# A change to a kernel

A Trainium2 kernel in Tile. Each change is traced through the code before it is run; then its result is given, and at the end why.

## The inputs

From the reference program:

~~~python
D_MODEL = 1024
BATCH = 1
SEQ = 1024
DEPTH = 1
GRID_W = 64
FN_GROUPS = 4
FN_GROUP_DIM = 64
FN_WIDTH = FN_GROUPS * FN_GROUP_DIM
NA_HEADS = 8
NA_HEAD_DIM = 64
NA_WIDTH = NA_HEADS * NA_HEAD_DIM
NA_KR_MAX = 8
NA_KC = 16
NA_QC = 16
NA_KCB = 2 * NA_KC
NA_NCB = GRID_W // NA_QC
NEG_INF = -1e30
SSM_GROUPS = 16
SSM_GROUP_DIM = 16
SSM_WIDTH = SSM_GROUPS * SSM_GROUP_DIM
SSM_STATE = 64
DT_MIN = 1e-3
DT_MAX = 1e-1
N_BRANCH = 3
D_FF = 4 * D_MODEL
D_IN = FN_WIDTH + 3 * NA_WIDTH + SSM_WIDTH + N_BRANCH * D_MODEL
RMS_EPS = 1e-6
kernel_name = 'hybrid_fnet_natten_s5_encoder'
_drawn_inputs = setup_inputs
def setup_inputs(seed: int = 0) -> dict:
    key = jax.random.key(seed)
    ks = jax.random.split(key, 24)
    L = DEPTH
    def nrm(i, shape, scale):
        return scale * jax.random.normal(ks[i], shape, jnp.float32)
    n_idx = jnp.arange(SSM_STATE, dtype=jnp.float32)
    shp_a = (L, 2, SSM_GROUPS, SSM_STATE)
    return {
        'x': nrm(0, (BATCH, SEQ, D_MODEL), 1.0),
        'g_mix': 1.0 + nrm(1, (L, D_MODEL), 0.01),
        'w_in': nrm(2, (L, D_MODEL, D_IN), D_MODEL ** -0.5),
        'na_rpb': nrm(3, (L, NA_HEADS, 2 * NA_KR_MAX - 1, 2 * NA_KC - 1), 0.02),
        'ssm_a_re': -0.5 + nrm(4, shp_a, 0.01),
        'ssm_a_im': math.pi * n_idx + nrm(5, shp_a, 0.01),
        'ssm_log_dt': jax.random.uniform(ks[6], (L, 2, SSM_GROUPS), jnp.float32,
                                         math.log(DT_MIN), math.log(DT_MAX)),
        'ssm_b_re': nrm(7, (L, 2, SSM_GROUPS, SSM_STATE, SSM_GROUP_DIM), (2 * SSM_GROUP_DIM) ** -0.5),
        'ssm_b_im': nrm(8, (L, 2, SSM_GROUPS, SSM_STATE, SSM_GROUP_DIM), (2 * SSM_GROUP_DIM) ** -0.5),
        'ssm_c_re': nrm(9, (L, 2, SSM_GROUPS, SSM_GROUP_DIM, SSM_STATE), 2 ** -0.5),
        'ssm_c_im': nrm(10, (L, 2, SSM_GROUPS, SSM_GROUP_DIM, SSM_STATE), 2 ** -0.5),
        'ssm_d': nrm(11, (L, SSM_WIDTH), 1.0),
        'w_glu': nrm(12, (L, SSM_WIDTH, SSM_WIDTH), SSM_WIDTH ** -0.5),
        'w_br_fn': nrm(13, (L, FN_WIDTH, D_MODEL), FN_WIDTH ** -0.5),
        'w_br_na': nrm(14, (L, NA_WIDTH, D_MODEL), NA_WIDTH ** -0.5),
        'w_br_ssm': nrm(15, (L, SSM_WIDTH, D_MODEL), SSM_WIDTH ** -0.5),
        'w_out': nrm(16, (L, D_MODEL, D_MODEL), D_MODEL ** -0.5),
        'g_ffn': 1.0 + nrm(17, (L, D_MODEL), 0.01),
        'w_up': nrm(18, (L, D_MODEL, D_FF), D_MODEL ** -0.5),
        'w_down': nrm(19, (L, D_FF, D_MODEL), D_FF ** -0.5),
        'g_final': 1.0 + nrm(20, (D_MODEL,), 0.01),
    }
def setup_inputs(seed=0):
    import zlib
    import numpy as np
    out = dict(_drawn_inputs(seed))
    spreads = {}
    factors = {'g_mix': 8.0, 'na_rpb': 29.078, 'ssm_a_re': 64.0, 'g_ffn': 33.291, 'g_final': 35.121}
    for name, (base, spread) in spreads.items():
        noise = np.random.default_rng([zlib.crc32(name.encode()), seed]).standard_normal(out[name].shape)
        drawn = base * np.exp(spread * noise) if base else spread * noise
        out[name] = __import__('jax').numpy.asarray(drawn.astype(out[name].dtype))
    for name, factor in factors.items():
        out[name] = (out[name] * factor).astype(out[name].dtype)
    return out
~~~

## The kernel

This version passes the check below. Parts that the changes do not touch are left out, as marked.

~~~python
import math
from contextlib import ExitStack
import numpy as np
import concourse.bass as bass
import concourse.tile as tile
from concourse import mybir
from concourse._compat import with_exitstack
F32 = mybir.dt.float32
F32R = mybir.dt.float32r
I32 = mybir.dt.int32
AF = mybir.ActivationFunctionType
ALU = mybir.AluOpType
P = 128
D = 1024
N = 1024
W = 64
H2 = 512
EPS = 1e-6
TC = 8
NK = 128
MAGIC = 12582912.0
LOG2E = 1.4426950408889634
LN2_HI = 0.693145751953125
LN2_LO = 1.42860682030941723212e-6
TWO_PI = 2.0 * math.pi
# ... lines 26 to 28 left out
EXP_C = [1.0 / math.factorial(i) for i in range(9)]
SIN_T = float(np.nextafter(np.float32(TWO_PI), np.float32(0)))
CS = (0, 8, 24, 32)
JT = (0, 1, 1, 2)
class Side:
    def __init__(self, gen, rate):
        self.gen = gen
        self.rate = rate
        self.credit = 0.0
        self.done = False
    def step(self):
        if not self.done:
            try:
                next(self.gen)
            except StopIteration:
                self.done = True
    def tick(self):
        self.credit += self.rate
        while self.credit >= 1.0 and not self.done:
            self.credit -= 1.0
            self.step()
    def finish(self):
        while not self.done:
            self.step()
class Trunk:
    def __init__(self, ctx, tc, aps):
# ... lines 55 to 57 left out
        self.sp = ctx.enter_context(tc.tile_pool(name="sp", bufs=36))
        self.wp = ctx.enter_context(tc.tile_pool(name="wp", bufs=4))
        self.mp = ctx.enter_context(tc.tile_pool(name="mp", bufs=21))
        self.cp = ctx.enter_context(tc.tile_pool(name="cp", bufs=1))
        self.tp = ctx.enter_context(tc.tile_pool(name="tp", bufs=1))
        self.pp = ctx.enter_context(tc.tile_pool(name="pp", bufs=8, space=bass.MemoryType.PSUM))
# ... lines 64 to 69 left out
        self.u_scr = self.nc.dram_tensor("u_scr", (256, 1024), F32, kind="Internal").ap()
        self.b_scr = self.nc.dram_tensor("b_scr", (8, 2, P, 1024), F32, kind="Internal").ap()
        self.y_scr = self.nc.dram_tensor("y_scr", (2, 8, 16, 8, 128), F32, kind="Internal").ap()
        self.t_scr = self.nc.dram_tensor("t_scr", (3, 8, P, 1024), F32, kind="Internal").ap()
        self.x_scr = self.nc.dram_tensor("x_scr", (8, P, 1024), F32, kind="Internal").ap()
        self.h_scr = self.nc.dram_tensor("h_scr", (16, 7, P, 512), F32, kind="Internal").ap()
        self.v_scr = self.nc.dram_tensor("v_scr", (4, W, 8, 4, P), F32, kind="Internal").ap()
    def name(self, s):
        self.n += 1
        return f"{s}_{self.n}"
    def s(self, shape, dt=F32, nm="s"):
        return self.sp.tile(shape, dt, tag="s", name=self.name(nm))
    def m(self, shape, dt=F32, nm="m"):
        return self.mp.tile(shape, dt, tag="m", name=self.name(nm))
    def c(self, shape, dt=F32, nm="c"):
        nm = self.name(nm)
        return self.cp.tile(shape, dt, tag=nm, name=nm)
    def tiny(self, shape, dt=F32, nm="t", bufs=4):
        return self.tp.tile(shape, dt, tag=nm, name=self.name(nm), bufs=bufs)
    def ps(self, shape):
        return self.pp.tile(shape, F32, tag="ps", name=self.name("ps"))
    def dma(self, out, in_):
        return self.nc.sync.dma_start(out=out, in_=in_)
    def tick(self):
        for s in list(self.sides):
            s.tick()
            if s.done:
                self.sides.remove(s)
    def side(self, gen, rate):
        s = Side(gen, rate)
        self.sides.append(s)
        return s
    def w_raw(self, i):
        if i >= len(self.wq) or i in self.wraw or i in self.wsplit:
            return
        src, shape = self.wq[i]
        t = self.wp.tile(shape, F32, tag="w", name=self.name("wr"))
        self.dma(t, src)
        self.wraw[i] = t
    def w_cut(self, i):
        if i >= len(self.wq) or i in self.wsplit:
            return
        self.w_raw(i)
        r = self.wraw.pop(i)
        shape = self.wq[i][1]
        big = shape[1] * shape[2] > 512
        hi = self.s(shape, F32R, "wh") if big else self.m(shape, F32R, "wh")
        lo = self.s(shape, F32R, "wl") if big else self.m(shape, F32R, "wl")
        self.nc.scalar.copy(hi, r)
        self.nc.vector.tensor_tensor(out=lo, in0=r, in1=hi.bitcast(F32), op=ALU.subtract)
        self.wsplit[i] = (hi, lo)
    def w_next(self, count=1, ahead=1, far=2):
        i = self.wpos
        self.wpos += count
        for j in range(i, i + count):
            self.w_cut(j)
        got = [self.wsplit.pop(j) for j in range(i, i + count)]
        self.w_ahead(ahead, far)
        return got
    def w_ahead(self, cut, raw):
        for j in range(self.wpos, self.wpos + raw):
            self.w_raw(j)
        for j in range(self.wpos, self.wpos + cut):
            self.w_cut(j)
    def mm(self, out, pairs, start=True, stop=True, more=False):
        last = len(pairs) - 1
        for i, (l, r) in enumerate(pairs):
            self.nc.tensor.matmul(out=out, lhsT=l, rhs=r, start=start and i == 0, stop=stop and i == last,
                                  skip_group_check=more)
    def mm_main(self, out, pairs, every=3):
        last = len(pairs) - 1
        for i, (l, r) in enumerate(pairs):
            self.nc.tensor.matmul(out=out, lhsT=l, rhs=r, start=i == 0, stop=i == last)
            if i % every == every - 1:
                self.tick()
    @staticmethod
    def three(lh, ll, rh, rl):
        return [(lh, rh), (lh, rl), (ll, rh)]
    def proj(self, w, act, half, blocks=False):
        wh, wl = w
        ps = self.ps([P, H2])
        pairs = []
        for k in range(8):
            rh, rl = (t[:, k % 2, :] for t in act[half][k // 2])
            if blocks:
                rh, rl = (t.rearrange("p (r j c) -> p j r c", j=4, c=16) for t in (rh, rl))
            pairs += self.three(wh[:, k, :], wl[:, k, :], rh, rl)
        self.mm_main(ps, pairs)
        return ps
    def split(self, hi, lo, src, scale=None):
        nc = self.nc
        if scale is None:
            nc.scalar.copy(hi, src)
            nc.vector.tensor_tensor(out=lo, in0=src, in1=hi.bitcast(F32), op=ALU.subtract)
        else:
            nc.scalar.mul(hi, src, scale)
            nc.vector.scalar_tensor_tensor(out=lo, in0=src, scalar=scale, in1=hi.bitcast(F32), op0=ALU.mult, op1=ALU.subtract)
    def rstd(self, ss):
        V = self.nc.vector
        y, h, t = (self.tiny([P, 1], F32, x, 4) for x in ("ry", "rh", "rt"))
        V.tensor_scalar(out=h, in0=ss, scalar1=-0.5 / D, scalar2=-0.5 * EPS, op0=ALU.mult, op1=ALU.add)
        V.tensor_scalar(out=y.bitcast(I32), in0=h.bitcast(I32), scalar1=-0.5, scalar2=519526879.0, op0=ALU.mult, op1=ALU.add)
        for _ in range(3):
            V.scalar_tensor_tensor(out=t, in0=y, scalar=h, in1=y, op0=ALU.mult, op1=ALU.mult)
            V.scalar_tensor_tensor(out=y, in0=t, scalar=1.5, in1=y, op0=ALU.add, op1=ALU.mult)
        return y
    def norm_a(self, x, h=None):
        q = self.s([P, D], F32, "h") if h is None else h
        ss = self.tiny([P, 1], F32, "ss", 4)
        self.nc.scalar.activation(q, x, AF.Square, accum_out=ss)
        h = x if h is None else h
        self.nc.vector.tensor_scalar_mul(h, x, self.rstd(ss))
        return h
    def norm_b(self, hs, act, half, k, g):
        ps = self.ps([P, H2])
        for j in range(4):
            self.nc.tensor.transpose(ps[:, P * j:P * j + P], hs[j][:, k * P:(k + 1) * P], self.ident)
        hi, lo = act[half][k // 2]
        self.split(hi[:, k % 2, :], lo[:, k % 2, :], ps, g[:, k:k + 1])
    def act_tiles(self, half, nm):
        return [(self.s([P, 2, H2], F32R, nm + "h"), self.s([P, 2, H2], F32R, nm + "l")) for _ in range(4)]
    def cmul(self, o, a, b, ta, tb, ea, eb, conj_b=False):
        M, S, A = ALU.mult, (ALU.add if conj_b else ALU.subtract), (ALU.subtract if conj_b else ALU.add)
        ea.tensor_tensor(out=ta, in0=a[0], in1=b[0], op=M)
        eb.tensor_tensor(out=tb, in0=a[1], in1=b[1], op=M)
        ea.tensor_tensor(out=o[0], in0=ta, in1=tb, op=S)
        ea.tensor_tensor(out=ta, in0=a[1], in1=b[0], op=M)
        eb.tensor_tensor(out=tb, in0=a[0], in1=b[1], op=M)
        ea.tensor_tensor(out=o[1], in0=ta, in1=tb, op=A)
    def stt(self, out, in0, scalar, in1, op0, op1, t):
        G = self.nc.gpsimd
        G.tensor_scalar(out=t, in0=in0, scalar1=scalar, scalar2=None, op0=op0)
        G.tensor_tensor(out=out, in0=t, in1=in1, op=op1)
    def exp16(self, out, x, t):
        G, V = self.nc.gpsimd, self.nc.vector
# ... lines 205 to 215 left out
    def ssm_params(self):
        nc, V, G, a = self.nc, self.nc.vector, self.nc.gpsimd, self.a
# ... lines 218 to 229 left out
        T = lambda i: pt[:, i, :]
        TT = lambda o, x, y, op: G.tensor_tensor(out=o, in0=x, in1=y, op=op)
        TS = lambda o, x, s1, s2, o1, o2: G.tensor_scalar(out=o, in0=x, scalar1=s1, scalar2=s2, op0=o1, **({} if o2 is None else {"op1": o2}))
# ... lines 233 to 327 left out
        V.tensor_tensor(out=ddiag, in0=dd.unsqueeze(2).to_broadcast([16, 16, 16]),
                        in1=self.eye16.unsqueeze(1).to_broadcast([16, 16, 16]), op=ALU.mult)
        self.ssm_dd = ddiag
        yield
    def renorm(self, c, s, t1, t2):
        V = self.nc.gpsimd
        V.tensor_tensor(out=t1, in0=c, in1=c, op=ALU.mult)
        V.tensor_tensor(out=t2, in0=s, in1=s, op=ALU.mult)
        V.tensor_tensor(out=t1, in0=t1, in1=t2, op=ALU.add)
        V.tensor_scalar(out=t1, in0=t1, scalar1=-0.5, scalar2=1.5, op0=ALU.mult, op1=ALU.add)
        V.tensor_tensor(out=c, in0=c, in1=t1, op=ALU.mult)
        V.tensor_tensor(out=s, in0=s, in1=t1, op=ALU.mult)
    def ssm_turn_a(self, q):
        V, G = self.nc.vector, self.nc.gpsimd
        sh = [P, 4, NK]
        f, n = self.m(sh, F32, "ef"), self.m(sh, F32, "en")
        tn = self.ssm_keep[:, 1, 4 * q:4 * q + 4]
        V.tensor_tensor(out=f, in0=tn.unsqueeze(2).to_broadcast(sh), in1=self.kidx.unsqueeze(1).to_broadcast(sh), op=ALU.mult)
        V.tensor_scalar(out=n, in0=f, scalar1=MAGIC, scalar2=None, op0=ALU.add)
        V.tensor_scalar(out=n, in0=n, scalar1=MAGIC, scalar2=None, op0=ALU.subtract)
        V.tensor_tensor(out=f, in0=f, in1=n, op=ALU.subtract)
        self.ssm_f.append((f, n))
    def ssm_turn_b(self, q):
        V, A = self.nc.vector, self.nc.scalar
        f, n = self.ssm_f[q]
        self.ssm_f[q] = None
        E = self.s([P, 2, 4, NK], F32, "E")
        A.activation(E[:, 1], f, AF.Sin, scale=SIN_T)
        A.activation(n, f, AF.Sin, scale=0.5 * SIN_T)
        A.activation(n, n, AF.Square)
        V.tensor_scalar(out=E[:, 0], in0=n, scalar1=-2.0, scalar2=1.0, op0=ALU.mult, op1=ALU.add)
        self.ssm_E.append(E)
    def ssm_prep(self, q):
        nc, V, G, A = self.nc, self.nc.vector, self.nc.gpsimd, self.nc.scalar
        g0 = 4 * q
        gs = slice(g0, g0 + 4)
        pa, bbar, bhat = self.ssm_pa, self.ssm_bb, self.ssm_bh
        def product(out, x, y, sh):
            t = self.m(sh, F32, "pt")
            V.tensor_tensor(out=t, in0=x[1], in1=y[1], op=ALU.mult)
            V.tensor_tensor(out=out[:, 0], in0=x[0], in1=y[0], op=ALU.mult)
            yield
            V.tensor_tensor(out=out[:, 0], in0=out[:, 0], in1=t, op=ALU.subtract)
            V.tensor_tensor(out=t, in0=x[1], in1=y[0], op=ALU.mult)
            yield
            V.tensor_tensor(out=out[:, 1], in0=x[0], in1=y[-1], op=ALU.mult)
            V.tensor_tensor(out=out[:, 1], in0=out[:, 1], in1=t, op=ALU.subtract if len(y) == 3 else ALU.add)
            yield
        U = self.m([P, 4, NK], F32, "U")
        self.dma(U, self.u_scr[64 * q:64 * q + 64].rearrange("(g c) (s k) -> (c s) g k", g=4, k=NK))
        AA = self.s([P, 2, 4, 8, 16], F32, "AA")
# ... lines 379 to 381 left out
        BB = self.s([P, 2, 4, 16, 8], F32, "BB")
# ... lines 383 to 385 left out
        AA = AA.rearrange("p i g s c -> p i g (s c)")
        bz = self.m([P, 2, 4, 64], F32, "bz")
        G.memset(bz, 0.0)
        for i in range(2):
            A.copy(bz[0:64, i, :, 0:16], bbar[0:64, i, gs, :])
            A.copy(bz[64:128, i, :, 32:48], bbar[64:128, i, gs, :])
        yield
        for _ in range(6 if q == 0 else 0):
            yield
        BT = self.s([P, 4, 2, P], F32, "BT")
        for b in range(2):
            ps = self.ps([P, 2, 2, P])
            for j in range(2):
                for i in range(2):
                    nc.tensor.transpose(ps[:, j, i, :], BB[:, i, 2 * b + j].rearrange("p c s -> p (c s)"), self.ident)
            A.copy(BT[:, 2 * b:2 * b + 2], ps)
            yield
        ps = self.ps([64, 4, P])
# ... lines 404 to 407 left out
        kt = self.m([16, 4, 16], F32, "kt")
        A.copy(kp[:, :, 7:15, :], psv[0:16])
        A.copy(kp[:, :, 0:7, :], psv[32:48, :, 0:7, :])
        A.copy(kt, psv[32:48, :, 7, :])
        yield
        V.tensor_tensor(out=kt, in0=kt, in1=self.ssm_dd[:, gs, :], op=ALU.add)
        V.tensor_tensor(out=kp[:, :, 7, :], in0=kp[:, :, 7, :], in1=kt, op=ALU.add)
        yield
        M = self.m([P, 4, P], F32, "M")
# ... lines 417 to 420 left out
    def ssm_data(self, q):
        nc, V, G, A = self.nc, self.nc.vector, self.nc.gpsimd, self.nc.scalar
        AA, BT, M, U = self.ssm_mat.pop(q)
        sh = [P, 4, NK]
        E = self.ssm_E[q]
        self.ssm_E[q] = None
        L = 4 * NK
        flat = lambda t: t.rearrange("p g k -> p (g k)")
        rz = self.m(sh, F32, "rz")
        V.tensor_tensor(out=rz, in0=self.ssm_keep[:, 0, 4 * q:4 * q + 4].unsqueeze(2).to_broadcast(sh),
                        in1=self.kmask.unsqueeze(1).to_broadcast(sh), op=ALU.mult)
# ... lines 432 to 439 left out
        V.tensor_tensor(out=ta, in0=pv[0], in1=E[:, 0], op=ALU.mult)
        V.tensor_tensor(out=tb, in0=pv[1], in1=E[:, 1], op=ALU.mult)
        yield
        V.tensor_tensor(out=tc_, in0=pv[1], in1=E[:, 0], op=ALU.mult)
        V.tensor_tensor(out=td, in0=pv[0], in1=E[:, 1], op=ALU.mult)
        yield
        V.tensor_tensor(out=ta, in0=ta, in1=tb, op=ALU.add)
        V.tensor_tensor(out=tc_, in0=tc_, in1=td, op=ALU.subtract)
# ... lines 448 to 458 left out
        V.tensor_tensor(out=ta, in0=zs[0], in1=E[:, 0], op=ALU.mult)
        V.tensor_tensor(out=tb, in0=zs[1], in1=E[:, 1], op=ALU.mult)
        yield
        V.tensor_tensor(out=td, in0=zs[1], in1=E[:, 0], op=ALU.mult)
        V.tensor_tensor(out=tc_, in0=zs[0], in1=E[:, 1], op=ALU.mult)
        yield
        V.tensor_tensor(out=ta, in0=ta, in1=tb, op=ALU.subtract)
        V.tensor_tensor(out=tc_, in0=tc_, in1=td, op=ALU.add)
        yield
        yield
        ps = self.ps(sh)
# ... lines 470 to 473 left out
        Y = self.m(sh, F32, "Y")
        A.copy(Y, ps)
        yield
        self.dma(self.y_scr[q // 2, :, :, q % 2 * 4:q % 2 * 4 + 4].rearrange("s c g k -> (s c) g k"), Y)
        self.y_done += 1
    def ssm_gelu(self, hf):
        V, G, A = self.nc.vector, self.nc.gpsimd, self.nc.scalar
# ... lines 481 to 491 left out
        V.scalar_tensor_tensor(out=t1, in0=t1, scalar=1.0 / 0.044715, in1=yT, op0=ALU.add, op1=ALU.mult)
        yield
        A.activation(t1, t1, AF.Tanh, scale=0.044715 * math.sqrt(2.0 / math.pi))
        yield
        V.scalar_tensor_tensor(out=g2, in0=t1, scalar=1.0, in1=yT, op0=ALU.add, op1=ALU.mult)
        self.g2[hf] = g2
        yield
    def ssm(self):
        self.g2, self.ssm_E, self.ssm_f, self.ssm_mat = {}, [], [], {}
        yield from self.ssm_params()
        def matrices():
            for q in range(4):
                while len(self.ssm_mat) > 1:
                    yield
                yield from self.ssm_prep(q)
        def data():
            for q in range(4):
                while q not in self.ssm_mat:
                    yield
                yield from self.ssm_data(q)
        glw = []
        def after():
            for hf in range(2):
                while self.y_done < 2 * hf + 2:
                    yield
                if hf == 1:
                    glw.append(self.m([P, 2, 2, P], F32, "glw"))
                    self.dma(glw[0], self.a["w_glu"])
                yield from self.ssm_gelu(hf)
        self.y_done = 0
        gens = [data(), matrices(), after()]
        while gens:
            for g in list(gens):
                try:
                    next(g)
                except StopIteration:
                    gens.remove(g)
            yield
        nc, V, A = self.nc, self.nc.vector, self.nc.scalar
        wh, wl = self.m([P, 2, 2, P], F32R, "glh"), self.m([P, 2, 2, P], F32R, "gll")
        self.split(wh, wl, glw.pop())
        g = []
        for hf in range(2):
            gh, gl = self.s([P, 1024], F32R, "gh"), self.s([P, 1024], F32R, "gl")
            self.split(gh, gl, self.g2[hf].rearrange("p s k -> p (s k)"), 0.5)
            g.append((gh, gl))
            yield
        for _ in range(3):
            yield
        for o in range(2):
            y3 = self.s([P, NK, 8], F32, "y3")
            for half in range(2):
                ps = self.ps([P, H2])
                pairs = []
                for k in range(2):
                    sl = slice(half * H2, half * H2 + H2)
                    pairs += self.three(wh[:, o, k, :], wl[:, o, k, :], g[k][0][:, sl], g[k][1][:, sl])
                self.mm(ps, pairs)
                tg = self.m([P, 4, NK], F32, "tg")
                A.activation(tg, ps.rearrange("p (s k) -> p s k", k=NK), AF.Tanh, scale=0.5)
                yield
                s4 = slice(4 * half, 4 * half + 4)
                V.scalar_tensor_tensor(out=y3[:, :, s4].rearrange("p k s -> p s k"), in0=tg, scalar=1.0,
                                       in1=self.g2[o][:, s4, :], op0=ALU.add, op1=ALU.mult)
                yield
            yield from self.spill(o, y3.rearrange("p k s -> p (k s)"), 0.25)
        self.spilled.add("ssm")
    def spill(self, ct, y, scale=None):
        hi, lo = self.s([P, N], F32R, "sph"), self.s([P, N], F32R, "spl")
        self.split(hi, lo, y, scale)
        yield
        self.dma(self.b_scr[ct, 0], hi.bitcast(F32))
        self.dma(self.b_scr[ct, 1], lo.bitcast(F32))
        yield
    def unspill(self, ct0, kt):
        got = []
        for k in range(kt):
            row = []
            if kt == 4:
                t = [self.s([P, N], F32R, "act") for _ in range(2)]
                for i in range(2):
                    self.dma(t[i].bitcast(F32), self.b_scr[ct0 + k, i])
                row = [tuple(x[:, H2 * half:H2 * half + H2] for x in t) for half in range(2)]
            else:
                for half in range(2):
                    t = [self.m([P, H2], F32R, "act") for _ in range(2)]
                    for i in range(2):
                        self.dma(t[i].bitcast(F32), self.b_scr[ct0 + k, i, :, H2 * half:H2 * half + H2])
                    row.append(tuple(t))
            got.append(row)
        return got
    def fft(self):
        nc, V, A, G = self.nc, self.nc.vector, self.nc.scalar, self.nc.gpsimd
        ct = self.m([P, 2, 256], F32R, "ct")
        G.dma_start(out=ct, in_=self.a["dft_c"].rearrange("i p x -> p i x"))
        cols = self.tiny([P, 4, 2], F32R, "alt", 1)
        G.dma_start(out=cols, in_=self.a["dft_n"])
        Y = [self.s([P, N], F32, "yf") for _ in range(2)]
        for par in range(2):
            tab = [[self.s([P, 2, 2, 256], F32R, "pt") for _ in range(2)] for _ in range(2)]
            for i in range(2):
                for b in range(2):
                    G.dma_start(out=tab[i][b], in_=self.a["dft_p"][par, i, b])
            yield
            for u in range(2):
                zh, zl = self.zf[u][par]
                vh, vl = self.s([P, 4, 256], F32R, "vh"), self.s([P, 4, 256], F32R, "vl")
                for b in range(2):
                    ps = self.ps([P, 2, 256])
                    for i in range(2):
                        t = slice((2 * b + i) * P, (2 * b + i + 1) * P)
                        self.mm(ps[:, i, :], self.three(zh[:, t], zl[:, t], ct[:, 0, :], ct[:, 1, :]))
                    yield
                    self.split(vh[:, 2 * b:2 * b + 2, :], vl[:, 2 * b:2 * b + 2, :], ps)
                    yield
                pa, pb = self.ps([P, H2]), self.ps([P, H2])
                for ps, cs in ((pa, 0), (pb, 1)):
                    pairs = []
                    for nt in range(4):
                        c = slice(cs * P, cs * P + P)
                        th, tl = tab[0][nt // 2][:, nt % 2, cs, :], tab[1][nt // 2][:, nt % 2, cs, :]
                        pairs += self.three(vh[:, nt, c], vl[:, nt, c], th, tl)
                    self.mm(ps[:, 0:256], pairs)
                    yield
                if par == 0:
                    pairs = []
                    for nt in range(4):
                        pairs += [(vh[:, nt, 0:P], cols[:, nt, :]), (vl[:, nt, 0:P], cols[:, nt, :])]
                    self.mm(pa[:, 256:258], pairs)
                bs = self.m([P, 256], F32, "bs")
                A.copy(bs, pb[:, 0:256])
                yield
                y = Y[u]
                if par == 0:
                    V.tensor_tensor(out=y[:, 0:H2:2], in0=pa[:, 0:256], in1=bs, op=ALU.subtract)
                    V.tensor_copy(y[:, H2:H2 + 1], pa[:, 256:257])
                    V.tensor_tensor(out=y[:, H2 + 2:N:2][:, ::-1], in0=pa[:, 1:256], in1=bs[:, 1:256], op=ALU.add)
                else:
                    V.tensor_tensor(out=y[:, 1:H2:2], in0=pa[:, 0:256], in1=bs, op=ALU.subtract)
                    V.tensor_tensor(out=y[:, H2 + 1:N:2][:, ::-1], in0=pa[:, 0:256], in1=bs, op=ALU.add)
                yield
        for u in range(2):
            yield from self.spill(6 + u, Y[u])
        self.spilled.add("fn")
    def attn_in(self, ps, half, qk, is_q):
        nc, V, A = self.nc, self.nc.vector, self.nc.scalar
        sl = slice(half * H2, half * H2 + H2)
        for h in range(2):
            own, oth = slice(64 * h, 64 * h + 64), slice(64 - 64 * h, 128 - 64 * h)
            if is_q:
                t = qk["q", h]
                A.mul(t[own, sl], ps[own], 0.125)
                V.scalar_tensor_tensor(out=t[oth, sl], in0=ps[own], scalar=0.125, in1=t[own, sl].bitcast(F32),
                                       op0=ALU.mult, op1=ALU.subtract)
            else:
                t, lo = qk["k", h], qk["kl", h]
                A.copy(t[own, sl], ps[own])
                self.dma(t[oth, sl].bitcast(F32), t[own, sl].bitcast(F32))
                V.tensor_tensor(out=lo[own, sl], in0=ps[own], in1=t[own, sl].bitcast(F32), op=ALU.subtract)
                self.dma(lo[oth, sl].bitcast(F32), lo[own, sl].bitcast(F32))
    def attn_pair(self, pr, qk):
        nc, V, A, G = self.nc, self.nc.vector, self.nc.scalar, self.nc.gpsimd
        grid = lambda t: t.rearrange("p (r c) -> p r c", c=W)
        vj, bm, st = {}, {}, {}
        OT = self.s([P, N], F32, "OT")
        OTv = grid(OT)
        units = [(h, j, half) for j in range(4) for half in range(2) for h in range(2)]
        nu = len(units)
        def load_v(i):
            h, j = i % 2, i // 2
            t = self.m([P, 4, P], F32R, "vj")
            src = self.v_scr[:, CS[j]:CS[j] + 32, 2 * pr + h].rearrange("r c g x -> r c (g x)")
            G.dma_start(out=t.rearrange("p g x -> p (g x)").bitcast(F32), in_=src)
            vj[h, j] = t
        def bias(u):
            h, j, half = units[u]
            t = self.m([P, 384], F32, "bm")
            G.dma_start(out=t, in_=self.a["rpb"][2 * pr + h, half, JT[j]])
            bm[u] = t
        def scores(u):
            h, j, half = units[u]
            c0 = H2 * half + P * j
            at = (slice(None), slice(4 * half, 4 * half + 12), slice(CS[j], CS[j] + 32))
            ps = self.ps([P, H2])
            self.mm(ps[:, 0:384], [(qk["q", h][:, c0:c0 + P], grid(qk[k, h])[at]) for k in ("k", "kl")])
            sm = self.m([P, 384], F32, "sm")
            mx = self.tiny([P, 1], F32, "mx", 4)
            V.tensor_tensor_reduce(out=sm, in0=ps[:, 0:384], in1=bm.pop(u), scale=-1.0, scalar=3.0e38,
                                   op0=ALU.add, op1=ALU.min, accum_out=mx)
            st[u] = (sm, mx)
        def power(u):
            sm, mx = st[u]
            su = self.tiny([P, 1], F32, "su", 4)
            A.activation(sm, sm, AF.Exp, bias=mx, scale=-1.0, accum_out=su)
            st[u] = (sm, su)
        def weights(u):
            sm, su = st[u]
            rc = self.tiny([P, 1], F32, "rc", 4)
            V.reciprocal(rc, su)
            if u % 2:
                A.mul(sm, sm, rc)
            else:
                V.tensor_scalar_mul(sm, sm, rc)
            st[u] = sm
        def turn(u):
            h, j, half = units[u]
            sm = st.pop(u)
            ps = self.ps([P, 3, P])
            for i in range(3):
                nc.tensor.transpose(ps[:, i, :], sm[:, i * P:(i + 1) * P], self.ident)
            st["p", u] = p = self.s([P, 2, 3, P], F32R, "p")
            self.split(p[:, 0], p[:, 1], ps)
        def values(u):
            h, j, half = units[u]
            ps = self.ps([P, 2, 2, P])
            vt = vj.pop((h, j))
            for hf in range(2):
                p = st.pop(("p", u - 2 + 2 * hf))
                for i in range(3):
                    nc.tensor.matmul(out=ps[:, hf], lhsT=vt[:, i + hf, :], rhs=p[:, :, i, :],
                                     start=i == 0, stop=i == 2)
            st["o", u] = ps
        def out(u):
            h, j, half = units[u]
            ps = st.pop(("o", u))
            hs, ot = slice(64 * h, 64 * h + 64), slice(64 * (1 - h), 64 * (1 - h) + 64)
            tmp = self.m([P, 2, P], F32, "ot")
            A.copy(tmp[hs], ps[ot, :, 0])
            V.tensor_tensor(out=tmp[hs], in0=ps[hs, :, 1], in1=tmp[hs], op=ALU.add)
            V.tensor_tensor(out=OTv[hs, :, 16 * j:16 * j + 16].rearrange("p (h r) c -> p h r c", h=2),
                            in0=ps[hs, :, 0].rearrange("p h (r c) -> p h r c", c=16), in1=tmp[hs].rearrange("p h (r c) -> p h r c", c=16), op=ALU.add)
        load_v(0)
        for i in range(4):
            bias(i)
        yield
        load_v(1)
        yield
        yield
        for _ in range(4):
            yield
        for i in range(nu + 8):
            if 0 <= i - 2 < nu:
                weights(i - 2)
            if i >= 8 and units[i - 8][2] == 1:
                out(i - 8)
            if i < nu:
                scores(i)
            if 0 <= i - 4 < nu:
                turn(i - 4)
            if i < nu:
                power(i)
            if i >= 6 and i - 6 < nu and units[i - 6][2] == 1:
                values(i - 6)
            if i + 4 < nu:
                bias(i + 4)
            if i % 2 == 1 and i // 2 + 2 < 8:
                load_v(i // 2 + 2)
            yield
        yield from self.spill(2 + pr, OT)
    def consts(self):
        nc = self.nc
        k = self.c([P, 400], F32, "konst")
        self.dma(k, self.a["konst"])
        self.gs = self.c([P, 2, 8], F32, "gs")
        self.dma(self.gs, self.a["gs"])
        self.ident = k[:, 0:P]
        self.sigma = k[:, P:P + 1]
        self.eye16 = k[0:16, 0:16]
        self.kidx = k[:, 144:272]
        self.kmask = k[:, 272:400]
    def g_row(self, nm):
        t = self.s([P, D], F32, nm)
        self.nc.gpsimd.dma_start(out=t, in_=self.a[nm].partition_broadcast(P))
        return t
    def queue(self):
        a = self.a
        wi = lambda i: (a["w_in"][i], [P, 8, P])
        q = [wi(14), wi(15)]
        q += [(a["w_v"][i], [P, 2, H2]) for i in range(4)]
        for step in self.steps:
            if step[0] == "q":
                q += [wi(2 + int(step[1])), wi(6 + int(step[1]))]
            elif step == "fn":
                q += [wi(0), wi(1)]
            elif step[0] in "tg":
                bi, d = int(step[1]), int(step[2])
                nm, br, kt, _ = self.order[bi]
                if step[0] == "t" or (bi, d) not in self.early:
                    q += [wi(16 + 8 * br + d)]
                if step[0] == "t":
                    self.early.add((bi, d))
                else:
                    q += [(a["w_br_" + nm][d], [P, kt, P])]
        q += [(a["w_out"][0, i], [P, 2, H2]) for i in range(4)]
        q += [(a["w_out"][1, i // 2][:, i % 2:i % 2 + 1, :], [P, 1, H2]) for i in range(8)]
        self.wq = q
    def run(self):
        nc, V, A, G = self.nc, self.nc.vector, self.nc.scalar, self.nc.gpsimd
        self.order = (("ssm", 2, 2, 0), ("na", 1, 4, 2), ("fn", 0, 2, 6))
        self.steps = ("t10 t11 q0 t12 q1 t13 t14 q2 t15 q3 t16 t17 fn u0 g00 g01 g02 at g03 g04 g05 g06 g07 u1 "
                      "g10 g11 g12 g13 g14 g15 u2 g16 g17 g20 g21 g22 g23 g24 g25 g26 g27").split()
        self.early = set()
        self.queue()
        self.zf, self.spilled = [], set()
        xs = []
        def load_x():
            xs.append(self.s([P, D], F32, "x"))
            t = len(xs) - 1
            self.dma(xs[t], self.a["x"][t * P:(t + 1) * P, :])
        load_x()
        self.consts()
        for _ in range(3):
            load_x()
        self.w_raw(0)
        self.w_raw(1)
        for _ in range(4):
            load_x()
        hT = []
        uts = [self.s([P, 8, NK], F32, "uT") for _ in range(2)]
        for t in range(4):
            self.norm_a(xs[t])
        self.w_cut(0)
        for half in range(2):
            hT.append(self.act_tiles(half, "hT"))
            for k in range(8):
                self.norm_b(xs[4 * half:4 * half + 4], hT, half, k, self.gs[:, 0])
                if half == 0 and k == 3:
                    self.w_cut(1)
            xs[4 * half:4 * half + 4] = [None] * 4
            if half == 0:
                ws = self.w_next(2, 0, 1)
                for t in range(4, 8):
                    self.norm_a(xs[t])
            for i in range(2):
                ps = self.proj(ws[i], hT, half)
                A.copy(uts[i][:, :, 64 * half:64 * half + 64].rearrange("p s k -> p k s"), ps.rearrange("p (k s) -> p k s", s=8))
        ssm = Side(self.ssm(), 0.4)
        del xs
        for i in range(2):
            self.dma(self.u_scr[P * i:P * i + P], uts[i].rearrange("p s k -> p (s k)"))
        del uts, ws
        wv = self.w_next(4, 1, 2)
        self.sides.append(ssm)
        for t in range(8):
            half, c0 = t // 4, (t % 4) * P
            ps = self.ps([P, H2])
            pairs = []
            for k in range(8):
                rh, rl = hT[half][k // 2]
                pairs += self.three(rh[:, k % 2, c0:c0 + P], rl[:, k % 2, c0:c0 + P], wv[k // 2][0][:, k % 2, :], wv[k // 2][1][:, k % 2, :])
            self.mm_main(ps, pairs)
            vt = self.s([P, 8, 2, 64], F32R, "vt")
            psv = ps.rearrange("p (h c) -> p h c", c=64)
            self.split(vt[:, :, 0, :], vt[:, :, 1, :], psv)
            r = 2 * (t % 2)
            self.dma(self.v_scr[r:r + 2, :, :, t // 2].rearrange("r c h x -> (r c) h x"),
                     vt.rearrange("p h i c -> p h (i c)").bitcast(F32))
        del wv, rh, rl
        heads = {}
        def qk_in(pr):
            qk = {}
            for i in range(2):
                w = self.w_next(1, 1, 2)[0]
                for h in range(2):
                    qk["qk"[i], h] = self.s([P, N], F32R, "qk")
                    if i == 1:
                        qk["kl", h] = self.s([P, N], F32R, "qk")
                for half in range(2):
                    self.attn_in(self.proj(w, hT, half, i == 0), half, qk, i == 0)
            heads[pr] = qk
        def attention():
            for pr in range(4):
                while pr not in heads:
                    yield
                yield from self.attn_pair(pr, heads.pop(pr))
        def fn_in():
            for i in range(2):
                w = self.w_next(1, 1, 2)[0]
                ps0 = self.proj(w, hT, 0)
                ps1 = self.proj(w, hT, 1)
                t1 = self.m([P, H2], F32, "ft")
                A.copy(t1, ps1)
                zh, zl = self.s([P, 2, H2], F32R, "fh"), self.s([P, 2, H2], F32R, "fl")
                for par, op in enumerate((ALU.add, ALU.subtract)):
                    z = self.m([P, H2], F32, "fz")
                    V.tensor_tensor(out=z, in0=ps0, in1=t1, op=op)
                    self.split(zh[:, par], zl[:, par], z)
                self.zf.append([(zh[:, par], zl[:, par]) for par in range(2)])
        acc = [None] * 8
        mg = [[None] * 2 for _ in range(4)]
        acts = {}
        def gate(bi, d):
            nm, br, kt, ct = self.order[bi]
            act = acts[bi]
            early = (bi, d) in self.early
            if early:
                wb, = self.w_next(1, 1, 2)
            else:
                wg, wb = self.w_next(2, 1, 2)
            if bi == 0:
                acc[d] = self.s([P, N], F32, "mg")
            for half in range(2):
                sl = slice(half * H2, half * H2 + H2)
                tg = self.m([P, H2], F32, "tg")
                if early:
                    self.dma(tg, self.t_scr[bi, d][:, sl])
                else:
                    ps = self.proj(wg, hT, half)
                    A.activation(tg, ps, AF.Tanh, scale=0.5)
                pb = self.ps([P, H2])
                pairs = []
                for k in range(kt):
                    pairs += self.three(wb[0][:, k, :], wb[1][:, k, :], *act[k][half])
                self.mm_main(pb, pairs)
                if bi == 0:
                    V.scalar_tensor_tensor(out=acc[d][:, sl], in0=tg, scalar=1.0, in1=pb, op0=ALU.add, op1=ALU.mult)
                    continue
                V.scalar_tensor_tensor(out=tg, in0=tg, scalar=1.0, in1=pb, op0=ALU.add, op1=ALU.mult)
                V.tensor_tensor(out=acc[d][:, sl], in0=acc[d][:, sl], in1=tg, op=ALU.add)
                if bi == 2:
                    for q in (2 * half, 2 * half + 1):
                        if d % 4 == 0:
                            mg[q][d // 4] = (self.s([P, 4, 256], F32R, "mh"), self.s([P, 4, 256], F32R, "ml"))
                        hi, lo = mg[q][d // 4]
                        self.split(hi[:, d % 4, :], lo[:, d % 4, :], acc[d][:, 256 * q:256 * q + 256], 0.5)
            if bi == 2:
                acc[d] = None
        def logits(bi, d):
            wg, = self.w_next(1, 1, 2)
            for half in range(2):
                ps = self.proj(wg, hT, half)
                tg = self.m([P, H2], F32, "tg")
                A.activation(tg, ps, AF.Tanh, scale=0.5)
                self.dma(self.t_scr[bi, d][:, half * H2:half * H2 + H2], tg)
        at, fft = None, None
        need = (lambda: ssm, lambda: at, lambda: fft)
        def fetch(bi):
            need[bi]().finish()
            acts[bi] = self.unspill(self.order[bi][3], self.order[bi][2])
# ... lines 931 to 955 left out
        def channels(half, k):
            ps = self.ps([P, H2])
            for j in range(4):
                nc.tensor.transpose(ps[:, P * j:P * j + P], hp[4 * half + j][:, k * P:(k + 1) * P], self.ident)
            if k < 4:
                ra[half, k] = self.s([P, 2, H2], F32, "ra")
            t = ra[half, k % 4][:, k // 4]
            raw[half][k] = t
            A.mul(t, ps, self.gs[:, 1, k:k + 1])
            return ps
        def operand(j, kk, src):
            t = self.s([P, 2, H2], F32R, "fb")
            fb[j][kk] = t
            self.split(t[:, 0], t[:, 1], src)
        ff = FeedForward(self, fb, lambda j: more_operands(j))
        x1 = [self.s([P, D], F32, "x1") for _ in range(8)]
        for c in range(2):
            wo = self.w_next(4 + 4 * c, 8 if c == 0 else 0, 8 if c == 0 else 1)
            cs = slice(c * H2, c * H2 + H2)
            for t in range(8):
                xr = self.m([P, H2], F32, "xr")
# ... lines 977 to 979 left out
                for k in range(8):
                    mh, ml = mg[t // 2][k // 4]
                    ts_ = slice((t % 2) * P, (t % 2) * P + P)
                    wh, wl = (w[:, k % 2, :] for w in wo[k // 2]) if c == 0 else (w[:, 0, :] for w in wo[k])
                    pairs += self.three(mh[:, k % 4, ts_], ml[:, k % 4, ts_], wh, wl)
# ... lines 985 to 1036 left out
class FeedForward:
    AHEAD_UP = 6
    AHEAD_SUMS = 9
    AHEAD_DOWN = 5
    RAW_DOWN = 9
    FIRST = 3
    GROUP = 4
    PAIRS = 16
    def __init__(self, trunk, fb, more_operands):
        self.t = trunk
        self.nc = trunk.nc
        self.fb = fb
        self.more_operands = more_operands
        self.wu, self.ua, self.uw, self.ub = {}, {}, {}, {}
        self.hid, self.keep = {}, {}
        self.wd, self.da, self.dops, self.banks = {}, {}, {}, {}
    def split(self, nm, src):
        t = self.t.s([P, 2, H2], F32R, nm)
        self.t.split(t[:, 0], t[:, 1], src)
        return t
    def up_load(self, c):
        if c >= self.PAIRS or c in self.wu:
            return
        self.wu[c] = []
        for i in range(2):
            r = self.t.s([P, 8, P], F32, "wu") if c == self.FIRST - 1 else self.t.wp.tile([P, 8, P], F32, tag="w", name=self.t.name("wu"))
            self.t.dma(r, self.t.a["w_up"][2 * c + i])
            self.wu[c].append(r)
    def up_block(self, c, i, h):
        return self.wu[c][i - 1][:, 4 * h - 4:4 * h, :].rearrange("p k x -> p (k x)")
    def up_sum(self, c, j):
        if j in (1, 2, 4):
            return
        a = lambda i, h: self.up_block(c, i, h)
        u = self.ua
        x, y, op = {5: lambda: (a(2, 1), a(2, 2), ALU.add), 6: lambda: (u[c, 5], a(1, 1), ALU.subtract),
                    3: lambda: (a(1, 2), u[c, 6], ALU.subtract), 7: lambda: (a(1, 1), a(2, 1), ALU.subtract)}[j]()
        u[c, j] = self.t.m([P, H2], F32, "us")
        self.nc.vector.tensor_tensor(out=u[c, j], in0=x, in1=y, op=op)
    def up_prep(self, c, j):
        src = self.up_block(c, 1 if j < 4 else 2, 1 if j == 1 else 2) if j in (1, 2, 4) else self.ua[c, j]
        self.uw[c, j] = self.split("uw", src)
        if j == 3:
            del self.ua[c, 5], self.ua[c, 6], self.ua[c, 3]
        if j == 7:
            del self.ua[c, 7]
        if j == 4:
            del self.wu[c]
    def up_run(self, c, j):
        t, nc, V, A, G = self.t, self.nc, self.nc.vector, self.nc.scalar, self.nc.gpsimd
# ... lines 1087 to 1091 left out
        ps = self.ub[c, row]
        pairs = []
        for kk in range(4):
            f = self.fb[j][kk]
            ks = slice(kk * P, kk * P + P)
            pairs += t.three(w[:, 0, ks], w[:, 1, ks], f[:, 0], f[:, 1])
        t.mm(ps, pairs, start=first, more=not first)
        if c == self.PAIRS - 1:
            self.fb[j] = None
        if j in (1, 5, 6):
            k = t.m([P, H2], F32, "k")
            A.copy(k, ps)
            self.keep[c, j] = k
            return
# ... lines 1106 to 1136 left out
    def combine(self, x, y, op):
        o = self.t.m([P, H2], F32, "hs")
        self.nc.vector.tensor_tensor(out=o, in0=x, in1=y, op=op)
        return o
    def store(self, c, j, x):
        self.nc.gpsimd.dma_start(out=self.t.h_scr[c, j - 1], in_=x)
    def down_load(self, g, j, p):
        if j in (1, 2):
            t = self.t
            self.wd[g, p, j] = (t.wp.tile([P, D], F32, tag="w", name=t.name("wd")) if j == 1 else t.s([P, D], F32, "wd"))
            self.down_block(g, p, j, 0)
        elif j == 6:
            for i in (1, 2):
                self.down_block(g, p, i, 1)
    def down_block(self, g, p, i, h):
        cs = slice(h * H2, h * H2 + H2)
        self.t.dma(self.wd[g, p, i][:, cs], self.t.a["w_down"][2 * (self.GROUP * g + p) + i - 1][:, 0, cs])
    def sum_load(self, r, h):
        for q in range(4):
            t, cs = 4 * r + q, slice(h * H2, h * H2 + H2)
            if self.x1[t] is None:
                self.x1[t] = self.t.s([P, D], F32, "x1")
            self.t.dma(self.x1[t][:, cs], self.t.x_scr[t][:, cs])
    def down_raw(self, g, j, p):
        r = self.t.m([P, H2], F32, "da")
        self.t.dma(r, self.t.h_scr[self.GROUP * g + p, j - 1])
        self.da[g, j, p] = r
    def down_prep(self, g, j, p):
        V = self.nc.vector
        b = {(i, h): self.wd[g, p, i][:, h * H2 - H2:h * H2] for i in (1, 2) for h in (1, 2) if (g, p, i) in self.wd}
        T = self.ua
# ... lines 1168 to 1188 left out
    def down_mm(self, g, j, p, tiles, start, stop):
        a, b = self.dops[g, j, p]
        for q in tiles:
            ts_ = slice(q * P, q * P + P)
            self.t.mm(self.banks[j][q], self.t.three(a[:, 0, ts_], a[:, 1, ts_], b[:, 0], b[:, 1]), start=start, stop=stop, more=j not in (1, 2, 5))
    def down_run(self, g, j, p):
# ... lines 1195 to 1208 left out
        for q in range(4):
            t = 4 * at[0] + q
            cs = slice(at[1] * H2, at[1] * H2 + H2)
            if final:
                for i in range(self.GROUP):
# ... lines 1214 to 1224 left out
    def square(self, t, h, cs):
        if t not in self.o:
            self.o[t] = self.t.s([P, D], F32, "o")
        q = self.t.m([P, cs.stop - cs.start], F32, "sq")
        self.nc.scalar.activation(q, self.x1[t][:, cs], AF.Square, accum_out=self.ss[:, h, t:t + 1])
    def weigh(self, t, h):
        cs = slice(h * H2, h * H2 + H2)
        self.nc.vector.tensor_tensor(out=self.o[t][:, cs], in0=self.x1[t][:, cs], in1=self.g_fin[:, cs], op=ALU.mult)
    def leave(self, ts):
        tr, A, V = self.t, self.nc.scalar, self.nc.vector
        n, at = len(ts), slice(ts[0], ts[-1] + 1)
        y, h, t = (tr.tiny([P, 4], F32, x, 4)[:, 0:n] for x in ("ry", "rh", "rt"))
        V.tensor_tensor(out=t, in0=self.ss[:, 0, at], in1=self.ss[:, 1, at], op=ALU.add)
        V.tensor_scalar(out=h, in0=t, scalar1=-0.5 / D, scalar2=-0.5 * EPS, op0=ALU.mult, op1=ALU.add)
        V.tensor_scalar(out=y.bitcast(I32), in0=h.bitcast(I32), scalar1=-0.5, scalar2=519526879.0, op0=ALU.mult, op1=ALU.add)
# ... lines 1240 to 1246 left out
        for i, k in enumerate(ts):
            o = self.o[k]
            late = 1 if k < 4 else 0
            for c in (1 - late, late):
                cs = slice(c * H2, c * H2 + H2)
                if c == late:
                    V.scalar_tensor_tensor(out=o[:, cs], in0=self.x1[k][:, cs], scalar=y[:, i:i + 1], in1=self.g_fin[:, cs], op0=ALU.mult, op1=ALU.mult)
# ... lines 1254 to 1256 left out
    def upto(self, name, steps, i, ahead, what):
        at = self.done.get(name, 0)
        for s in steps[at:i + ahead + 1]:
            what(*s)
        self.done[name] = max(at, min(len(steps), i + ahead + 1))
    def begin(self):
        n, first = self.PAIRS, range(self.FIRST)
        up = [(c, j) for j in (1, 2, 5, 6, 3, 7) for c in first]
        for c in range(self.FIRST, n):
            up.append((c, 1))
            up += [(k, 4) for k in (first if c == self.FIRST else (c - 1,))]
            up += [(c, j) for j in (2, 5, 6, 3, 7)]
        up.append((n - 1, 4))
        self.up = up
        self.done = {}
        for c in first:
            self.up_load(c)
    def early(self, count):
        self.upto("prep", self.up, count - 1, 0, self.up_prep)
# ... lines 1276 to 1302 left out
    def up_sum_of(self, c, j):
        self.up_load(c)
        self.up_sum(c, j)
    def down_feed(self, down, upto, i, most_raw=99, most_ops=99):
        def raw(g, j, p):
            self.down_raw(g, j, p)
            self.down_load(g, j, p)
            if g == 0 and p == (3 if j == 1 else 1) and j in (1, 5, 7, 4):
                self.sum_load(*{1: (0, 0), 5: (0, 1), 7: (1, 1), 4: (1, 0)}[j])
        upto("raw", down, i, min(self.RAW_DOWN, most_raw), raw)
        if most_ops >= 0:
            upto("ops", down, i, min(self.AHEAD_DOWN, most_ops), self.down_prep)
@with_exitstack
def tile_encoder(ctx: ExitStack, tc: tile.TileContext, aps):
    t = Trunk(ctx, tc, aps)
    t.run()
def _cut(x):
    f = np.asarray(x, np.float64)
    hi = f.astype(np.float32)
    b = hi.view(np.uint32).astype(np.uint64)
    b = ((b + 0x7FF + ((b >> 12) & 1)) >> 12) << 12
    hi = b.astype(np.uint32).view(np.float32)
    return hi, (f - hi).astype(np.float32)
# ... lines 1326 to 1403 left out
def kernel(**inputs):
# ... lines 1405 to 1408 left out
    for name, a in layout(inputs).items():
        arrays[f"in_{name}"] = a
        aps[name] = nc.dram_tensor(f"in_{name}", a.shape, mybir.dt.from_np(a.dtype), kind="ExternalInput").ap()
    aps["out"] = nc.dram_tensor("out_0_dram", (N, D), F32, kind="ExternalOutput").ap()
# ... lines 1413 to 1417 left out
~~~

## The check

Each version is built for the chip and then run in the instruction-level simulator with its race detector on. The run must end, and the outputs must be finite and agree with the reference within bounds. A version can fail by a data race, a semaphore race, a deadlock, NaN or inf, wrong values, a read of memory that it has not written, or a refusal by the build. The simulator fills memory that was never written with NaN and refuses most reads of bytes that still belong to an earlier tile. Tile gives a tile its slot at its first write; tiles of one tag take their slots in the order in which the code first writes them, while other ready work may be reordered; a deadlock over slots is found when the kernel is built.

## Change 1, to the kernel above

~~~diff
--- before.py
+++ after.py
@@ -714,12 +714,12 @@
         def out(u):
             h, j, half = units[u]
             ps = st.pop(("o", u))
-            hs, ot = slice(64 * h, 64 * h + 64), slice(64 * (1 - h), 64 * (1 - h) + 64)
+            hs = slice(64 * h, 64 * h + 64)
             tmp = self.m([P, 2, P], F32, "ot")
-            A.copy(tmp[hs], ps[ot, :, 0])
-            V.tensor_tensor(out=tmp[hs], in0=ps[hs, :, 1], in1=tmp[hs], op=ALU.add)
+            A.copy(tmp[0:64], ps[64:128, :, 0])
+            V.tensor_tensor(out=tmp[0:64], in0=ps[0:64, :, 1], in1=tmp[0:64], op=ALU.add)
             V.tensor_tensor(out=OTv[hs, :, 16 * j:16 * j + 16].rearrange("p (h r) c -> p h r c", h=2),
-                            in0=ps[hs, :, 0].rearrange("p h (r c) -> p h r c", c=16), in1=tmp[hs].rearrange("p h (r c) -> p h r c", c=16), op=ALU.add)
+                            in0=ps[0:64, :, 0].rearrange("p h (r c) -> p h r c", c=16), in1=tmp[hs].rearrange("p h (r c) -> p h r c", c=16), op=ALU.add)
         load_v(0)
         for i in range(4):
             bias(i)
~~~

### Trace

1. The diff has one hunk, in `out(u)` of `attn_pair`.
 - `hs, ot = ...` becomes `hs = slice(64 * h, 64 * h + 64)`; `ot` goes away.
 - `A.copy(tmp[hs], ps[ot, :, 0])` becomes `A.copy(tmp[0:64], ps[64:128, :, 0])`: tag "m" tile written, PSUM tag "ps" read.
 - The first add now reads `ps[0:64, :, 1]` and `tmp[0:64]`, and writes `tmp[0:64]`.
 - The second add writes `OTv[hs, ...]`, reads `ps[0:64, :, 0]`, and still reads `tmp[hs]`.

2. Which units reach `out`? `units = [(h, j, half) for j in range(4) for half in range(2) for h in range(2)]`. So u=0 is (0,0,0), u=1 (1,0,0), u=2 (0,0,1), u=3 (1,0,1), and the last, u=15, is (1,3,1). `out(i - 8)` runs where half is 1: u = 2, 3, 6, 7, 10, 11, 14, 15. Half of these have h=1.

3. What does PSUM hold? In `values(u)`, `ps` is [P, 2, 2, P]: dim 1 is hf, dim 2 the hi/lo part of p. The matmul is `lhsT=vt[:, i + hf, :]`, whose 128 columns come from `(g x)` of `v_scr[..., 2 * pr + h]`. The scratch is `(4, W, 8, 4, P)`, and its x of 128 is the `(i c)` of `vt.rearrange("p h i c -> p h (i c)")`: i=0 is the hi part of v, i=1 the lo part. Output partitions 0 to 63 are therefore v_hi times p, and 64 to 127 v_lo times p, for either head if the layout is the same for both.

4. Does the old code agree with that for h=1? It took `ps[hs, :, 0]` with hs = 64:128 as the main term, `ps[hs, :, 1]` as the cross term with p_lo, and `ps[ot, :, 0]` with ot = 0:64 as the other. With the store of step 3, partitions 64:128 hold v_lo x p, so the old sum would be v_lo p_hi + v_lo p_lo + v_hi p_hi. For h=0 it is v_hi p_hi + v_hi p_lo + v_lo p_hi. The old h=1 form lacks v_hi p_lo and carries v_lo p_lo instead, an error of the size of the rounding of p. The store shows no swap by head: `self.split(vt[:, :, 0, :], vt[:, :, 1, :], psv)` covers all eight heads alike. So the change to rows 0:64 is the more exact choice for both heads, and reading PSUM 0:64 is right for h=1.

5. h=0, u=2. hs = 0:64. The copy fills `tmp[0:64]` with v_lo p_hi; the add puts v_hi p_lo on top; the last add reads `tmp[hs]` = `tmp[0:64]`. This gives the same operands as before, and the result is unchanged.

6. h=1, u=3. hs = 64:128. The copy writes `tmp[0:64]`, and the first add writes `tmp[0:64]`. The final add reads `in1=tmp[hs].rearrange(...)`, which is `tmp[64:128]`. Who writes those partitions? `tmp = self.m([P, 2, P], F32, "ot")` is a fresh tile, and only the two lines above write it, both on rows 0:64. Nothing writes rows 64:128 under that name.

7. Could those bytes be valid all the same? The tile takes a slot of tag "m" (bufs=21) at its first write. Rows 64:128 of that slot then hold either an earlier tile's data ("sm", "bm", "vj", "k" style tiles filled the full 128 partitions) or, on a slot never used, nothing. The check states that most reads of bytes that still belong to an earlier tile are refused, and that unwritten memory is NaN. No schedule lets u=3 find its own data there, for the tile has no writer of those rows. By `attn_pair` the m slots have been turned over by many tiles, so the refusal is the more likely form than a NaN.

8. Are the other operands legal? The copy moves PSUM 64:128 to SBUF 0:64, on ScalarE, as in the old h=0 case. The first add has one PSUM and one SBUF input, both at partition 0. The second has PSUM input at 0, SBUF input at 64 and output at 64; the two-SBUF-input quadrant hazard of the Trainium skill's "VectorE: DVE Perf Modes" concerns two SBUF tensor inputs, and here only one is in SBUF. One PSUM tensor input each keeps to the rule for PSUM. No count, tag or slot changes, so neither space nor slot order moves.

9. Ordering: copy, add, add depend on each other through `tmp` and `ps`, which Tile tracks. The read of `tmp[64:128]` has no matching writer to wait on, so the missing write and not a race is what would be met. Every pair of heads meets it at its first h=1 unit, u=3. The forecast is a refused read of `tmp[64:128]`, certain on every schedule; wrong values would come only if stale bytes were let through.

Verdict before the run: it reads memory that it has not written, or goes out of bounds (chance of passing: 2 in 100).

### Result

The version read memory that it had not written, or went out of bounds.

~~~text
RuntimeError: Attempt to read data for sbuf tensor ot_384_1980 (id: 308) accessed memory that's potentially conflicting with
  - z_329_1804 (line 83, id: 266)
~~~

## Trying a fix

Step 6 found this: `ot_384_1980` (id 308) is the `tmp` tile whose `tmp[hs]` read at h=1 lacks a writer. The earlier tile is `z_329_1804` (id 266), allocated at line 83, in `m`. The final add must read `tmp[0:64]`, where the sum lies, for either head.

~~~diff
--- before.py
+++ after.py
@@ -720,5 +720,5 @@
             V.tensor_tensor(out=tmp[0:64], in0=ps[0:64, :, 1], in1=tmp[0:64], op=ALU.add)
             V.tensor_tensor(out=OTv[hs, :, 16 * j:16 * j + 16].rearrange("p (h r) c -> p h r c", h=2),
-                            in0=ps[0:64, :, 0].rearrange("p h (r c) -> p h r c", c=16), in1=tmp[hs].rearrange("p h (r c) -> p h r c", c=16), op=ALU.add)
+                            in0=ps[0:64, :, 0].rearrange("p h (r c) -> p h r c", c=16), in1=tmp[0:64].rearrange("p h (r c) -> p h r c", c=16), op=ALU.add)
         load_v(0)
         for i in range(4):
~~~

All three instructions now use rows 0:64 of `tmp`, written by the copy and the first add. For h=1 the last add moves its result from partition 0 to `OTv[64:128]`; `attn_in` already makes such a move on VectorE for `t[oth, sl]`. No tile, slot or count changes. The remaining risk is values, but by step 4 rows 0:64 hold the v_hi terms for both heads, so the sum gains accuracy. Chance of passing: 95 in 100.

The patched version passed the check.

The run confirms that reading `tmp[0:64]` removes the refused read and that values stay within bounds; it was not run on a chip. The patch cures the fault and gives up no part of the change. The forecast's "rows 0:64 hold the v_hi terms" speaks of `ps`; rows 0:64 of `tmp` end as v_lo p_hi plus v_hi p_lo. Its gain in accuracy concerns h=1 alone, since by step 5 the sum for h=0 is unchanged, and it was not measured.

## Why change 1 failed

The check's rule decides: most reads of bytes that still belong to an earlier tile are refused, and the last add's read of `tmp[64:128]` was such a read. Before the change, the copy, the first add and the last read all used `tmp[hs]`, so written and read rows agreed for both heads.

A chip run would be harmed: for each h=1 head the last add would put stale rows 64:128 into `OTv[hs]` and leave the corrections in `tmp[0:64]` unused (not run).

The trace in hindsight. The forecast was right, and step 6 decided it. The passing run of the patched version bears out step 8 for the copy and the first add; the last add ran with its SBUF input at partition 0, not at 64 as in step 8. Step 3's row conclusion rests on the printed lines and not on that run: with the rows of h=1 swapped, the patched sum would be v_hi p_hi plus v_lo p_hi plus v_lo p_lo, which is the form that passed before the change.

Two statements are false. Step 3 says "whose 128 columns come from `(g x)`": `vt[:, i + hf, :]` fixes g, so the 128 columns are x alone, and g x together is 512. Step 7 lists "k" among earlier tiles, but `k` is made in `up_run` of `FeedForward`, which comes after attention.

The result settles step 7's doubt between refusal and NaN: refusal. Step 4's finding that the old h=1 sum has v_lo p_lo in place of v_hi p_lo follows from printed lines, but the difference was not measured; both forms passed the check.

To carry over. When a change fixes the partition rows of a temporary that was indexed by a variable slice, compare the rows of every later read with the rows written, for each value of the slice.
